# A change to a kernel

A Trainium2 kernel in Tile. Each change is traced through the code before it is run; then its result is given, and at the end why.

## The inputs

From the reference program:

~~~python
D_MODEL = 2048
BATCH = 1
SEQ = 1024
DEPTH = 1
GRID_W = 64
CTX_LEN = 256
N_MIXERS = 2
N_HEADS = 16
HEAD_DIM = D_MODEL // N_HEADS
NA_MAX_ROWS = 8
NA_COLS = 16
CONV_WIDTH = 3
N_EXPERTS = 16
EC_FACTOR = 2
D_FF_EXPERT = D_MODEL // 2
N_MOD = 6
RMS_EPS = 1e-6
NEG_INF = -1e30
N_CONV_LAYERS = (DEPTH + N_MIXERS - 1) // N_MIXERS
N_NA_LAYERS = DEPTH // N_MIXERS
kernel_name = "hybrid_shortconv_natten_ecmoe_dit"
_drawn_inputs = setup_inputs
def setup_inputs(seed: int = 0) -> dict:
    key = jax.random.key(seed)
    ks = jax.random.split(key, 20)
    D, F, E = D_MODEL, D_FF_EXPERT, N_EXPERTS
    nrm = jax.random.normal
    return {
        'x': nrm(ks[0], (BATCH, SEQ, D), jnp.float32),
        'c': nrm(ks[1], (BATCH, D), jnp.float32),
        'ctx': nrm(ks[2], (BATCH, CTX_LEN, D), jnp.float32),
        'c_ctx': nrm(ks[3], (D,), jnp.float32),
        'w_ada': nrm(ks[4], (DEPTH, D, N_MOD * D), jnp.float32) * (0.5 * D ** -0.5),
        'b_ada': nrm(ks[5], (DEPTH, N_MOD * D), jnp.float32) * 0.01,
        'norm_g': 1.0 + 0.02 * nrm(ks[6], (DEPTH, 2, D), jnp.float32),
        'conv_w_in': nrm(ks[7], (N_CONV_LAYERS, D, 3 * D), jnp.float32) * D ** -0.5,
        'conv_w': nrm(ks[8], (N_CONV_LAYERS, CONV_WIDTH, D), jnp.float32) * CONV_WIDTH ** -0.5,
        'conv_w_out': nrm(ks[9], (N_CONV_LAYERS, D, D), jnp.float32) * D ** -0.5,
        'attn_w_qkv': nrm(ks[10], (N_NA_LAYERS, D, 3 * D), jnp.float32) * D ** -0.5,
        'attn_w_out': nrm(ks[11], (N_NA_LAYERS, D, D), jnp.float32) * D ** -0.5,
        'attn_rpb': 0.1 * nrm(ks[12], (N_NA_LAYERS, N_HEADS, 2 * NA_MAX_ROWS - 1, 2 * NA_COLS - 1), jnp.float32),
        'w_router': nrm(ks[13], (DEPTH, D, E), jnp.float32) * D ** -0.5,
        'w1': nrm(ks[14], (DEPTH, E, D, F), jnp.float32) * D ** -0.5,
        'w3': nrm(ks[15], (DEPTH, E, D, F), jnp.float32) * D ** -0.5,
        'w2': nrm(ks[16], (DEPTH, E, F, D), jnp.float32) * F ** -0.5,
        'final_g': 1.0 + 0.02 * nrm(ks[17], (D,), jnp.float32),
    }
def setup_inputs(seed=0):
    import zlib
    import numpy as np
    out = dict(_drawn_inputs(seed))
    spreads = {}
    factors = {'b_ada': 3.645, 'norm_g': 3.933, 'final_g': 2.823}
    for name, (base, spread) in spreads.items():
        noise = np.random.default_rng([zlib.crc32(name.encode()), seed]).standard_normal(out[name].shape)
        drawn = base * np.exp(spread * noise) if base else spread * noise
        out[name] = __import__('jax').numpy.asarray(drawn.astype(out[name].dtype))
    for name, factor in factors.items():
        out[name] = (out[name] * factor).astype(out[name].dtype)
    return out
~~~

## The kernel

This version passes the check below. Parts that the changes do not touch are left out, as marked.

~~~python
from contextlib import ExitStack
import concourse.bass as bass
import concourse.tile as tile
from concourse import mybir
from concourse._compat import with_exitstack
F32 = mybir.dt.float32
F32R = mybir.dt.float32r
BF16 = mybir.dt.bfloat16
I32 = mybir.dt.int32
AF = mybir.ActivationFunctionType
OP = mybir.AluOpType
AX = mybir.AxisListType
P = 128
N = 1024
D = 2048
E = 16
F = 1024
CAP = 128
NC_ = N // P
KD = D // P
KF = F // P
EPS = 1e-6
NSLOT = 41
def dram(t, offset, *dims):
    return bass.AP(tensor=t.tensor, offset=t.offset + offset, ap=[list(d) for d in dims])
@with_exitstack
def hybrid_layer(ctx: ExitStack, tc: tile.TileContext, x, c, w_ada, b_ada, norm_g, w_in, w_conv, w_out,
# ... lines 28 to 31 left out
    consts = ctx.enter_context(tc.tile_pool(name="consts", bufs=1))
    slots = ctx.enter_context(tc.tile_pool(name="slots", bufs=NSLOT))
    scratch = ctx.enter_context(tc.tile_pool(name="scratch", bufs=1, space=bass.MemoryType.DRAM))
    psum = ctx.enter_context(tc.tile_pool(name="psum", bufs=2, space=bass.MemoryType.PSUM))
    ctx.enter_context(tc.manual_schedule())
    def slot(dtype=F32, name="s"):
        return slots.tile([P, 1024], dtype, name=name, tag="s")
    def acc_bank():
        return psum.tile([P, 512], F32, name="acc", tag="acc", bufs=6)
    def tr_bank():
        return psum.tile([P, 512], F32, name="tr", tag="tr", bufs=2)
    mm = nc.tensor.matmul
    def v3(t, b=128):
        return t.rearrange("p (a b) -> p a b", b=b)
    def split(raw, hi=None, lo=None):
        hi = slot(F32R, "hi") if hi is None else hi
        lo = slot(F32R, "lo") if lo is None else lo
        nc.scalar.copy(hi, raw)
        nc.vector.tensor_sub(lo, raw, hi.bitcast(F32))
        return hi, lo
    def rsqrt(y, v, t):
        nc.scalar.activation(y, v, AF.Sqrt)
        nc.vector.reciprocal(y, y)
        nc.vector.tensor_mul(t, y, y)
        nc.vector.tensor_mul(t, t, v)
        nc.vector.tensor_scalar(t, t, -0.5, 1.5, op0=OP.mult, op1=OP.add)
        nc.vector.tensor_mul(y, y, t)
    ident = consts.tile([P, P], F32, name="ident")
    iot = consts.tile([P, P], F32, name="iot")
    nc.gpsimd.iota(iot, pattern=[[1, P]], base=0, channel_multiplier=-1, allow_small_or_imprecise_dtypes=True)
    nc.vector.tensor_scalar(ident, iot, 0.0, None, op0=OP.is_equal)
    before = consts.tile([P, P], BF16, name="before")
    nc.vector.tensor_scalar(before, iot, 0.0, None, op0=OP.is_gt)
    ones_b = consts.tile([P, P], BF16, name="ones_b")
    nc.vector.memset(ones_b, 1.0)
    ones = consts.tile([P, 1], F32, name="ones")
# ... lines 68 to 72 left out
    rows = slot(name="rows")[:, :P]
    nc.scalar.dma_start(rows[0:16], dram(c, 0, [P, 16], [1, P]))
    nc.scalar.dma_start(rows[16:48], dram(norm_g, 0, [P, 32], [1, P]))
    nc.scalar.dma_start(rows[48:96], dram(w_conv, 0, [P, 48], [1, P]))
    nc.scalar.dma_start(rows[96:128], dram(b_ada, 0, [P, 32], [1, P]))
    xcol = []
    for j in range(KD):
        t = slot(name="xcol")
        nc.sync.dma_start(v3(t), dram(x, j * P, [D, P], [P * D, NC_], [1, P]))
        xcol.append(t)
    wr = consts.tile([P, KD, E], F32, name="wr")
    nc.scalar.dma_start(wr, dram(w_router, 0, [E, P], [P * E, KD], [1, E]))
    ps = tr_bank()
    nc.tensor.transpose(ps[:, :P], rows, ident)
    cols = consts.tile([P, P], F32, name="cols")
    nc.vector.tensor_copy(cols, ps[:, :P])
    silu_c = consts.tile([P, KD], F32, name="silu_c")
    nc.scalar.activation(silu_c, cols[:, 0:16], AF.Silu)
    ng1, ng2 = cols[:, 16:32], cols[:, 32:48]
    ba1 = cols[:, 96:112]
    nc.vector.tensor_scalar(cols[:, 112:128], cols[:, 112:128], 1.0, None, op0=OP.add)
    ba2 = cols[:, 112:128]
    def wc(i, j):
        return cols[:, 48 + 16 * i + j:49 + 16 * i + j]
    G1 = consts.tile([P, KD], F32, name="G1")
    S1 = consts.tile([P, KD], F32, name="S1")
    G2 = consts.tile([P, KD], F32, name="G2")
# ... lines 100 to 116 stand in the diff
        col = (2, 1, 0)[part] * D + j * P
# ... lines 118 to 125 stand in the diff
        t = slot(name="xT")
        for b in range(2):
            ps = tr_bank()
            for i in range(4):
                nc.tensor.transpose(ps[:, i * P:(i + 1) * P], xcol[j][:, (4 * b + i) * P:(4 * b + i + 1) * P], ident)
# ... lines 131 to 137 stand in the diff
        nc.vector.tensor_reduce(ss[:, j], v3(sq), axis=AX.X, op=OP.add)
        xcol[j] = None
    st = consts.tile([P, 3, NC_], F32, name="st")
    nc.vector.tensor_reduce(st[:, 0], ss.rearrange("p j c -> p c j"), axis=AX.X, op=OP.add)
    nc.vector.tensor_scalar(st[:, 1], st[:, 0], 1.0 / D, EPS, op0=OP.mult, op1=OP.add)
    rsqrt(st[:, 0], st[:, 1], st[:, 2])
    rrow = slot(name="rrow")
    for b in range(2):
        ps = tr_bank()
        for i in range(4):
            nc.tensor.transpose(ps[:, i * P:(i + 1) * P],
                                st[:, 0, 4 * b + i:4 * b + i + 1].to_broadcast([P, P]), ident)
        nc.scalar.copy(rrow[:, b * 512:(b + 1) * 512], ps)
    for j in range(KD):
        nc.gpsimd.tensor_tensor(xT_t[j], xT_t[j], rrow, op=OP.mult)
    raws, whl = {}, {}
    hhi, hlo = [None] * KD, [None] * KD
    def win_split(h):
        whl[h] = split(raws.pop(h))
    def conv_in_mm(banks, h, k8, first, last):
# ... lines 158 to 160 left out
        for i, (w, hh) in enumerate(((ws, hhi[k]), (ws, hlo[k]), (wl, hhi[k]))):
            for b in range(2):
                mm(banks[b], w, hh[:, b * 512:(b + 1) * 512], start=first and i == 0, stop=last and i == 2)
    banks = {n: [acc_bank(), acc_bank()] for n in range(3)}
    def conv_k(k):
        for n in range(3):
            conv_in_mm(banks[n], 2 * n + k // 8, k % 8, k == 0, k == KD - 1)
    def ada1_dve(i):
        g, q = divmod(i, 4)
        acc = ada1_acc[g]
        for kk in range(3):
            k = 4 * q + kk
            for m in range(2):
                w = v3(ada1_raw[i][m], 256)[:, kk]
                if k == 0:
                    nc.vector.tensor_scalar(acc[:, m], w, silu_c[:, k:k + 1], None, op0=OP.mult)
                else:
                    nc.vector.scalar_tensor_tensor(acc[:, m], w, silu_c[:, k:k + 1], acc[:, m],
                                                   op0=OP.mult, op1=OP.add)
    ada1_ps = {}
    def ada1_pe(i):
        g, q = divmod(i, 4)
        if q == 0:
            ada1_ps[g] = tr_bank()
        ps = ada1_ps[g]
        k = 4 * q + 3
        for m in range(2):
            w = v3(ada1_raw[i][m], 256)[:, 3]
            for b in range(2):
                mm(ps[:, 2 * m + b:2 * m + b + 1], w[:, b * P:(b + 1) * P], silu_c[:, k:k + 1],
                   start=q == 0 and m == 0 and b == 0, stop=False, skip_group_check=True)
    def hT(j):
        th = slot(name="hT")
        hi, lo = slot(F32R, "hi"), slot(F32R, "lo")
        nc.scalar.activation(hi, xT_t[j], AF.Identity, bias=S1[:, j:j + 1], scale=G1[:, j:j + 1])
        nc.scalar.activation(th, xT_t[j], AF.Identity, bias=S1[:, j:j + 1], scale=G1[:, j:j + 1])
        xT_t[j] = None
        hhi[j], hlo[j] = hi, lo
        return lambda: nc.vector.tensor_sub(lo, th, hi.bitcast(F32))
# ... lines 200 to 213 stand in the diff
                    win_split(2 * n)
# ... lines 215 to 240 stand in the diff
    ada_raw, ada_acc = {}, {}
    def ada_load(i):
        if i >= len(ada_loads):
            return
        u, kk = ada_loads[i]
        m, q = ada_units[u]
        col = m * D + q * 512
        if kk == 0:
            a = wp.tile([P, 512], F32, name="ada_acc")
            nc.gpsimd.memset(a, 0.0)
            nc.gpsimd.dma_start(a[0:1], dram(b_ada, col, [512, 1], [1, 512]))
            ada_acc[u] = a
        t = w4("ada_raw").rearrange("p (a b) -> p a b", b=512)
        nc.sync.dma_start(t, dram(w_ada, kk * 2 * P * 6 * D + col, [6 * D, P], [P * 6 * D, 2], [1, 512]))
        ada_raw[i] = t
    def ada_use(i):
# ... lines 257 to 260 left out
        t, a = ada_raw.pop(i), ada_acc[u]
        for r in range(2):
            k = 2 * kk + r
            nc.vector.scalar_tensor_tensor(a, t[:, r], silu_c[:, k:k + 1], a, op0=OP.mult, op1=OP.add)
        if kk < 7:
            return
        ps = tr_bank()
# ... lines 268 to 272 left out
        else:
# ... lines 274 to 278 left out
            else:
                nc.vector.scalar_tensor_tensor(G2[:, s], ps[:, :4], 1.0, ng2[:, s], op0=OP.add, op1=OP.mult)
    zd = scratch.tile([KD, P, N], F32, name="zd")
    conv = {}
    def evac(n):
        j, part = divmod(n, 3)
        bk = banks.pop(n)
        if part == 0:
            u = w4("u")
            for b in range(2):
                nc.scalar.copy(u[:, b * 512:(b + 1) * 512], bk[b])
            conv[j] = u
        elif part == 1:
            u = conv[j]
            for b in range(2):
                s = slice(b * 512, (b + 1) * 512)
                nc.vector.tensor_mul(u[:, s], bk[b], u[:, s])
            t = w4("cv")
            nc.vector.tensor_scalar(t, u, wc(1, j), None, op0=OP.mult)
            nc.vector.scalar_tensor_tensor(t[:, 1:], u[:, :N - 1], wc(0, j), t[:, 1:], op0=OP.mult, op1=OP.add)
            nc.vector.scalar_tensor_tensor(t[:, :N - 1], u[:, 1:], wc(2, j), t[:, :N - 1], op0=OP.mult, op1=OP.add)
            conv[j] = t
        else:
            t = conv.pop(j)
            for b in range(2):
                s = slice(b * 512, (b + 1) * 512)
                nc.vector.tensor_mul(t[:, s], bk[b], t[:, s])
# ... lines 306 to 320 stand in the diff
        i = wo_n[0]
        if i >= len(wo_seq):
            return
        pt, q, kp = wo_seq[i]
        t = slot(name="woraw")
        nc.sync.dma_start(v3(t, 512), dram(w_out, 2 * kp * P * D + q * 512, [D, P], [P * D, 2], [1, 512]))
        wraw[i] = t
        wo_n[0] += 1
    def wo_split():
        i = wo_n[1]
        if i >= len(wo_seq):
# ... lines 332 to 349 stand in the diff
        pre.append((lambda kp=kp: z_load(0, kp)))
        if kp:
            pre.append((lambda kp=kp: z_split(0, kp - 1)))
        if kp in (1, 2, 3, 4):
            pre.append(wo_load)
        if kp in (4, 5):
            pre.append(wo_split)
    pre.append(lambda: z_split(0, 6))
    pre.append(lambda: x_load(0, 0))
    LAST = NH - 2
    na = 0
    for i in range(2):
        ada_load(na + i)
    for h in range(6, NH):
        n, half = divmod(h, 2)
        if h + LA < NH:
            raws[h + LA] = load_win(h + LA)
        for _ in range(2):
# ... lines 368 to 372 left out
        if half == 0:
            banks[n] = [acc_bank(), acc_bank()]
        for k8 in range(8):
            conv_in_mm(banks[n], h, k8, half == 0 and k8 == 0, half == 1 and k8 == 7)
            if h >= LAST:
                for _ in range(2):
                    if pre:
                        pre.pop(0)()
        whl.pop(h)
        if half:
            evac(n)
    while pre:
        pre.pop(0)()
    z_load(0, 7)
    work.close()
    mp = ctx.enter_context(tc.tile_pool(name="moe", bufs=2))
    p2 = ctx.enter_context(ExitStack())
    big = p2.enter_context(tc.tile_pool(name="big", bufs=2))
    wrp = consts.tile([P, KD, E], F32, name="wrp")
    nc.vector.tensor_tensor(wrp, wr, G2[:, :, None].to_broadcast([P, KD, E]), op=OP.mult)
    ps = tr_bank()
    for k in range(KD):
        mm(ps[:, :E], S2[:, k:k + 1].to_broadcast([P, P]), wr[:, k], start=k == 0, stop=k == KD - 1)
    rbias = consts.tile([P, E], F32, name="rbias")
    nc.vector.tensor_copy(rbias, ps[:, :E])
    g1b = big.tile([P, D], F32, name="g1b", bufs=1)
# ... lines 399 to 409 stand in the diff
        mm(bank, zl[:, zs], wh[:, ws], start=False, stop=k == KD - 1)
    ss2 = consts.tile([P, NC_, 4], F32, name="ss2")
    r2 = consts.tile([P, NC_], F32, name="r2")
    aff = consts.tile([P, NC_, E], F32, name="aff")
# ... lines 414 to 421 stand in the diff
        nc.vector.tensor_mul(t, bank, g1b[:, q * 512:(q + 1) * 512])
        xq = xblock(ch, q)
# ... lines 424 to 437 stand in the diff
        for i in range(4):
            nc.tensor.transpose(ps[:, i * P:(i + 1) * P], xq[:, i * P:(i + 1) * P], ident)
        xT = big.tile([P, 512], F32, name="x1T")
# ... lines 441 to 453 stand in the diff
            out_logits(*log_todo.pop(0))
# ... lines 455 to 466 stand in the diff
        nc.scalar.activation(lg, lg, AF.Exp, accum_out=sm[:, 3:4])
        nc.vector.reciprocal(sm[:, 3:4], sm[:, 3:4])
        nc.vector.tensor_scalar(aff[:, ch], lg, sm[:, 3:4], None, op0=OP.mult)
    def wo_ready(key):
        while key not in wo:
# ... lines 472 to 487 stand in the diff
                        z_split(0, 7)
# ... lines 489 to 513 stand in the diff
        for k in range(KD):
            chunks.append((w1, e * D * F + k * P * F, F, k in NAT))
            chunks.append((w3, e * D * F + k * P * F, F, k in NAT))
    def down_chunks(e):
        for hf in range(2):
            for k in range(KF):
                chunks.append((w2, e * F * D + k * P * D + hf * 1024, D, False))
    NAT = (1, 3, 5, 7)
    up_chunks(0)
    for e in range(1, E):
        up_chunks(e)
        down_chunks(e - 1)
    down_chunks(E - 1)
# ... lines 527 to 529 left out
    nload = [0]
    nsplit = [0]
    def c_load():
        i = nload[0]
        if i >= len(chunks):
            return
        src, off, stride, _ = chunks[i]
        t = slot(name="craw")
        nc.sync.dma_start(t, dram(src, off, [stride, P], [1, 1024]))
        craw[i] = t
        nload[0] += 1
    def c_split():
        i = nsplit[0]
        if i >= len(chunks):
            return
        if not is_nat(i):
            chl[i] = split(craw.pop(i))
        nsplit[0] += 1
    rows_e, rank_ps, rank_n = {}, {}, {}
    def rank_rows(e, c0, c1):
        if c0 == 0:
            rows_e[e] = slot(name="arow")
        for b in range(c0 // 4, (c1 + 3) // 4):
            lo, hi = max(c0, 4 * b), min(c1, 4 * b + 4)
            ps = tr_bank()
            for ch in range(lo, hi):
                nc.tensor.transpose(ps[:, (ch - 4 * b) * P:(ch - 4 * b + 1) * P],
                                    aff[:, ch, e:e + 1].to_broadcast([P, P]), ident)
            nc.scalar.copy(rows_e[e][:, lo * P:hi * P], ps[:, (lo - 4 * b) * P:(hi - 4 * b) * P])
    def rank_part(e, src, t0, t1):
        if e not in rank_ps:
            rank_ps[e] = acc_bank()
            rank_n[e] = 0
        ps, row = rank_ps[e], rows_e[e]
        a = aff[:, src, e:e + 1]
        g = mp.tile([P, N + P], BF16, name="cmp")
        m = min(max(src + 1, t0), t1)
        if m > t0:
            nc.vector.tensor_scalar(g[:, t0 * P:m * P], row[:, t0 * P:m * P], a, None, op0=OP.is_lt)
        if t1 > m:
            nc.vector.tensor_scalar(g[:, m * P:t1 * P], row[:, m * P:t1 * P], a, None, op0=OP.is_le)
        own = t0 <= src < t1
        if own:
            nc.vector.scalar_tensor_tensor(g[:, N:], row[:, src * P:(src + 1) * P], a, before,
                                           op0=OP.is_equal, op1=OP.mult)
        todo_mm = [(t, g[:, t * P:(t + 1) * P]) for t in range(t0, t1)]
        if own:
            todo_mm.append((src, g[:, N:]))
        def count():
            for t, w in todo_mm:
                mm(ps[:, t:t + 1], w, ones_b[:, :1], start=rank_n[e] == 0, stop=True, skip_group_check=True)
                rank_n[e] += 1
        rank_todo.append(count)
    rank_todo = []
# ... lines 584 to 644 stand in the diff
    def gather(e):
        idx = info[e][1]
        g = rowsbuf()
        nc.gpsimd.indirect_dma_start(out=g, out_offset=None, in_=x1d[:, :],
                                     in_offset=bass.IndirectOffsetOnAxis(ap=idx[:, :1], axis=0))
# ... lines 650 to 658 stand in the diff
        g = xg[e]
        ps = tr_bank()
# ... lines 661 to 666 stand in the diff
            nc.scalar.activation(t[:, s], ps[:, i * P:(i + 1) * P], AF.Identity, bias=S2[:, k:k + 1],
                                 scale=G2[:, k:k + 1])
        s = slice((b % 2) * 512, (b % 2 + 1) * 512)
        split(t[:, s], hi[:, s], lo[:, s])
    def use_chunk(i, banks, sf, sh, sl, first, last):
        if is_nat(i):
            w = craw.pop(i)
            for b in range(2):
                mm(banks[b], sf, w[:, b * 512:(b + 1) * 512], start=first, stop=last)
            return
        wh, wl = chl.pop(i)
        for w, a, f, l in ((wh, sh, first, False), (wl, sh, False, False), (wh, sl, False, last)):
            for b in range(2):
                mm(banks[b], a, w[:, b * 512:(b + 1) * 512], start=f, stop=l)
    hmid, hT2 = {}, {}
    def gate_up(e, ab, ub):
        hm = slot(name="hm")
        for b in range(2):
            s = slice(b * 512, (b + 1) * 512)
            nc.scalar.activation(hm[:, s], ab[b], AF.Silu)
            nc.vector.tensor_mul(hm[:, s], ub[b], hm[:, s])
        hmid[e] = hm
    def hid_part(e, b):
        if b == 0:
            hT2[e] = (slot(F32R, "hh"), slot(F32R, "hl"))
        hh, hl = hT2[e]
        hm = hmid[e]
        ps = tr_bank()
        for i in range(4):
            nc.tensor.transpose(ps[:, i * P:(i + 1) * P], hm[:, (4 * b + i) * P:(4 * b + i + 1) * P], ident)
        s = slice(b * 512, (b + 1) * 512)
# ... lines 698 to 704 stand in the diff
        while nsplit[0] <= min(i + SL, len(chunks) - 1):
            c_split()
        if nload[0] - i < K:
            c_load()
        return i
    def seg_up(e, hooks):
        ab = [acc_bank() for _ in range(2)]
        ub = [acc_bank() for _ in range(2)]
        for k in range(KD):
            t, xh, xl = xe[e][k // 8]
            s = slice((k % 8) * P, (k % 8 + 1) * P)
            for bk in (ab, ub):
                use_chunk(next_chunk(), bk, t[:, s], xh[:, s], xl[:, s], k == 0, k == KD - 1)
            for f in hooks.get(k, ()):
                f()
        xe.pop(e)
        gate_up(e, ab, ub)
    def seg_down(e, hooks, emit):
        hh, hl = hT2[e]
        for hf in range(2):
            yb = [acc_bank() for _ in range(2)]
            for k in range(KF):
                s = slice(k * P, (k + 1) * P)
                use_chunk(next_chunk(), yb, None, hh[:, s], hl[:, s], k == 0, k == KF - 1)
                for f in hooks.get(8 * hf + k, ()):
                    f()
            emit(hf, yb)
        hT2.pop(e)
# ... lines 733 to 750 stand in the diff
    fin = ctx.enter_context(tc.tile_pool(name="fin", bufs=1))
    g2b = fin.tile([P, D], F32, name="g2b")
# ... lines 753 to 760 stand in the diff
            h[0].append(lambda: rank_rows(e, 0, NC_))
            for k in range(NC_ + 1):
                h[k].append(rank_flush)
                if k < NC_:
                    h[k].append(lambda k=k: rank_part(e, k, 0, NC_))
            h[9] += [lambda: select(e), lambda: gather(e)]
# ... lines 767 to 772 stand in the diff
    h = up_hooks(2)
    h[2].append(lambda: hid_part(0, 0))
    h[3].append(lambda: hid_part(0, 1))
    seg_up(1, h)
    for e in range(E - 2):
        h = {k: [] for k in range(16)}
        h[3].append(lambda: hid_part(e + 1, 0))
        h[4].append(lambda: hid_part(e + 1, 1))
        for b in range(4):
            h[7 + 2 * b].append(lambda b=b: xe_part(e + 2, b))
        down_scatter(e, h)
        seg_up(e + 2, up_hooks(e + 3))
    L = E - 1
    oht = slot(F32R, "oht")
    h = {k: [] for k in range(16)}
    h[3].append(lambda: hid_part(L, 0))
    h[4].append(lambda: hid_part(L, 1))
# ... lines 790 to 796 stand in the diff
    down_scatter(L - 1, h)
    fg = [slot(name="fg") for _ in range(2)]
    for hf in range(2):
        nc.scalar.dma_start(fg[hf], dram(final_g, hf * 1024, [0, P], [1, 1024]))
    res = {}
    def res_load(ch):
        res[ch] = [slot(name="fin") for _ in range(2)]
        for hf in range(2):
            nc.sync.dma_start(res[ch][hf], accd[ch * P:(ch + 1) * P, hf * 1024:(hf + 1) * 1024])
    sf = consts.tile([P, NC_, 8], F32, name="sf")
    y = rowsbuf()
    yhl = {}
    def combine(ch, hf):
        yh, yl = yhl[hf]
        o = oht[:, ch * P:(ch + 1) * P]
        bk = [acc_bank() for _ in range(2)]
        for b in range(2):
            s = slice(b * 512, (b + 1) * 512)
            mm(bk[b], o, yh[:, s], start=True, stop=False)
            mm(bk[b], o, yl[:, s], start=False, stop=True)
        t = res[ch][hf]
        for b in range(2):
            s = slice(b * 512, (b + 1) * 512)
            nc.vector.tensor_add(t[:, s], bk[b], t[:, s])
        sq = slot(name="sq")
        nc.scalar.activation(sq, t, AF.Square, accum_out=sf[:, ch, hf:hf + 1])
    def last_emit(hf, yb):
        y_evac(L, y, hf, yb)
        yhl[hf] = split(y[:, hf * 1024:(hf + 1) * 1024])
    h = {k: [] for k in range(16)}
    for ch in range(NC_):
# ... lines 828 to 843 stand in the diff
    import numpy as np
    import concourse.bacc as bacc
    from concourse.bass_utils import run_bass_kernel_spmd
    nc = bacc.Bacc("TRN2", target_bir_lowering=False, num_devices=1)
    arrays, args = {}, []
    for name in _INS:
        a = np.ascontiguousarray(inputs[name])
        arrays[name] = a
        args.append(nc.dram_tensor(name, a.shape, mybir.dt.from_np(a.dtype), kind="ExternalInput").ap())
    o = nc.dram_tensor("out", (1, N, D), F32, kind="ExternalOutput").ap()
# ... lines 854 to 857 left out
~~~

## The check

Each version is built for the chip and then run in the instruction-level simulator with its race detector on. The run must end, and the outputs must be finite and agree with the reference within bounds. A version can fail by a data race, a semaphore race, a deadlock, NaN or inf, wrong values, a read of memory that it has not written, or a refusal by the build. The simulator fills memory that was never written with NaN and refuses most reads of bytes that still belong to an earlier tile. Tile gives a tile its slot at its first write; tiles of one tag take their slots in the order in which the code first writes them, while other ready work may be reordered; a deadlock over slots is found when the kernel is built.

## Change 1, to the kernel above

~~~diff
--- before.py
+++ after.py
@@ -100,17 +100,18 @@
     S2 = consts.tile([P, KD], F32, name="S2")
     def w4(name):
         return wp.tile([P, 1024], F32, name=name, tag="w4", bufs=6)
-    ada1_acc, ada1_raw = {}, {}
-    def load_ada1(i):
-        if i >= 32:
-            return
-        g, q = divmod(i, 4)
-        ada1_raw[i] = []
-        for m in range(2):
-            t = w4("wa")
-            nc.sync.dma_start(v3(t, 256), dram(w_ada, q * 4 * P * 6 * D + m * D + g * 256,
-                                               [6 * D, P], [P * 6 * D, 4], [1, 256]))
-            ada1_raw[i].append(t)
+    ada1_acc, ada1_raw, ada1_n = {}, {}, [0]
+    def load_ada1(upto):
+        while ada1_n[0] < min(upto, 32):
+            i = ada1_n[0]
+            g, q = divmod(i, 4)
+            ada1_raw[i] = []
+            for m in range(2):
+                t = slot(name="wa") if m and i < 16 else w4("wa")
+                nc.sync.dma_start(v3(t, 256), dram(w_ada, q * 4 * P * 6 * D + m * D + g * 256,
+                                                   [6 * D, P], [P * 6 * D, 4], [1, 256]))
+                ada1_raw[i].append(t)
+            ada1_n[0] += 1
     def load_win(h):
         n, half = divmod(h, 2)
         j, part = divmod(n, 3)
@@ -118,8 +119,7 @@
         t = slot(name="wraw")
         nc.sync.dma_start(v3(t), dram(w_in, half * 8 * P * 3 * D + col, [3 * D, P], [P * 3 * D, 8], [1, P]))
         return t
-    for i in range(3):
-        load_ada1(i)
+    load_ada1(6)
     ss = consts.tile([P, KD, NC_], F32, name="ss")
     xT_t = []
     for j in range(KD):
@@ -131,7 +131,7 @@
             nc.scalar.copy(t[:, b * 512:(b + 1) * 512], ps)
         xT_t.append(t)
         sq = slot(name="sq")
-        if j % 3 == 2:
+        if j % 2 == 1:
             nc.scalar.activation(sq, xcol[j], AF.Square)
         else:
             nc.gpsimd.tensor_tensor(sq, xcol[j], xcol[j], op=OP.mult)
@@ -200,14 +200,23 @@
     for n in range(3):
         raws[2 * n] = load_win(2 * n)
     lo_todo = []
+    def ada1_finish(g):
+        ps = ada1_ps.pop(g)
+        d2 = slice(2 * g, 2 * g + 2)
+        nc.vector.tensor_add(S1[:, d2], ps[:, 0:2], ba1[:, d2])
+        nc.vector.tensor_add(G1[:, d2], ps[:, 2:4], ba2[:, d2])
+        nc.vector.tensor_mul(G1[:, d2], G1[:, d2], ng1[:, d2])
+        lo_todo.extend([hT(2 * g), hT(2 * g + 1)])
     for g in range(8):
         ada1_acc[g] = wp.tile([P, 2, 256], F32, name="ada_acc")
         for q in range(4):
             i = 4 * g + q
             ada1_dve(i)
             ada1_pe(i)
-            load_ada1(i + 3)
-            if lo_todo and q < 2:
+            load_ada1(i + (7 if i < 12 else 4))
+            if q == 0 and g:
+                ada1_finish(g - 1)
+            if q in (1, 2) and lo_todo:
                 lo_todo.pop(0)()
             if g == 1 and q == 0:
                 for n in range(3):
@@ -215,26 +224,24 @@
             if g == 5 and q == 0:
                 for n in range(3):
                     win_split(2 * n + 1)
-            if g and q in (1, 2):
-                conv_k(2 * (g - 1) + q - 1)
-                if 2 * (g - 1) + q - 1 == 7:
+            if g and q in (2, 3):
+                k = 2 * (g - 1) + q - 2
+                conv_k(k)
+                if k == 7:
                     for n in range(3):
                         whl.pop(2 * n)
                         raws[2 * n + 1] = load_win(2 * n + 1)
-        acc, ps = ada1_acc.pop(g), ada1_ps.pop(g)
+        acc, ps = ada1_acc.pop(g), ada1_ps[g]
         for m in range(2):
             for b in range(2):
                 mm(ps[:, 2 * m + b:2 * m + b + 1], acc[:, m, b * P:(b + 1) * P], ones, start=False, stop=True,
                    skip_group_check=True)
-        d2 = slice(2 * g, 2 * g + 2)
-        nc.vector.tensor_add(S1[:, d2], ps[:, 0:2], ba1[:, d2])
-        nc.vector.tensor_add(G1[:, d2], ps[:, 2:4], ba2[:, d2])
-        nc.vector.tensor_mul(G1[:, d2], G1[:, d2], ng1[:, d2])
-        lo_todo += [hT(2 * g), hT(2 * g + 1)]
-    for f in lo_todo:
-        f()
-    conv_k(14)
-    conv_k(15)
+    ada1_finish(7)
+    for h in range(6, 9):
+        raws[h] = load_win(h)
+    for k in (14, 15):
+        lo_todo.pop(0)()
+        conv_k(k)
     mods = scratch.tile([2, D], F32, name="mods")
     ada_units = [(m, q) for m in (2, 3, 4, 5) for q in range(4)]
     ada_loads = [(u, kk) for u in range(len(ada_units)) for kk in range(8)]
@@ -306,15 +313,16 @@
             nc.gpsimd.dma_start(zd[j], t)
     NH = 96
     LA = 4
-    for h in range(6, 6 + LA):
-        raws[h] = load_win(h)
     for n in range(3):
         whl.pop(2 * n + 1)
+    for h in range(9, 6 + LA):
+        raws[h] = load_win(h)
     win_split(6)
     win_split(7)
     for n in range(3):
         evac(n)
-    wo_seq = [(pt, q, kp) for pt in range(2) for q in range(4) for kp in range(8)]
+    PARTS = ((0, 3), (3, 3), (6, 2))
+    wo_seq = [(pt, q, kp) for pt in range(3) for q in range(4) for kp in range(8)]
     wraw, wo, zraw, zhl, xq_t = {}, {}, {}, {}, {}
     wo_n = [0, 0]
     def wo_load():
@@ -332,18 +340,25 @@
             return
         wo[wo_seq[i]] = split(wraw.pop(i))
         wo_n[1] += 1
-    def z_load(pt, kp):
-        t = slot(name="zraw")
-        nc.sync.dma_start(v3(t, 512),
-                          zd[2 * kp:2 * kp + 2, :, pt * 512:(pt + 1) * 512].rearrange("k p t -> p k t"))
-        zraw[pt, kp] = t
-    def z_split(pt, kp):
-        zhl[pt, kp] = split(zraw.pop((pt, kp)))
+    def zk(pt):
+        return 1024 // (PARTS[pt][1] * P)
+    def z_load(pt, i):
+        c0, n = PARTS[pt]
+        t = slot(name="zraw")[:, :zk(pt) * n * P]
+        nc.sync.dma_start(v3(t, n * P), zd[i * zk(pt):(i + 1) * zk(pt), :, c0 * P:(c0 + n) * P]
+                          .rearrange("k p t -> p k t"))
+        zraw[pt, i] = t
+    def z_split(pt, i):
+        raw = zraw.pop((pt, i))
+        w = zk(pt) * PARTS[pt][1] * P
+        zhl[pt, i] = split(raw, slot(F32R, "hi")[:, :w], slot(F32R, "lo")[:, :w])
     def x_load(pt, q):
+        c0, n = PARTS[pt]
         xq_t[pt, q] = []
-        for i in range(2):
-            t = slot(name="xq")
-            nc.sync.dma_start(v3(t, 512), dram(x, (pt * 4 + 2 * i) * P * D + q * 512, [D, P], [P * D, 2], [1, 512]))
+        for i in range(0, n, 2):
+            m = min(2, n - i)
+            t = slot(name="xq")[:, :m * 512]
+            nc.sync.dma_start(v3(t, 512), dram(x, (c0 + i) * P * D + q * 512, [D, P], [P * D, m], [1, 512]))
             xq_t[pt, q].append(t)
     pre = []
     for kp in range(7):
@@ -399,11 +414,11 @@
     nc.gpsimd.dma_start(g1b, mods[0:1].to_broadcast([P, D]))
     x1d = scratch.tile([N, D], F32, name="x1d")
     accd = scratch.tile([N, D], F32, name="accd")
-    def out_mm(bank, ch, q, k):
-        pt, i = divmod(ch, 4)
-        zh, zl = zhl[pt, k // 2]
+    def out_mm(bank, pt, i, q, k):
+        kz, n = zk(pt), PARTS[pt][1]
+        zh, zl = zhl[pt, k // kz]
         wh, wl = wo[pt, q, k // 2]
-        zs = slice((k % 2) * 512 + i * P, (k % 2) * 512 + (i + 1) * P)
+        zs = slice((k % kz) * n * P + i * P, (k % kz) * n * P + (i + 1) * P)
         ws = slice((k % 2) * 512, (k % 2 + 1) * 512)
         mm(bank, zh[:, zs], wh[:, ws], start=k == 0, stop=False)
         mm(bank, zh[:, zs], wl[:, ws], start=False, stop=False)
@@ -414,8 +429,11 @@
     lg = consts.tile([P, E], F32, name="lg")
     sm = consts.tile([P, 4], F32, name="sm")
     lbank = {}
+    def part_of(ch):
+        pt = 0 if ch < 3 else 1 if ch < 6 else 2
+        return pt, ch - PARTS[pt][0]
     def xblock(ch, q):
-        pt, i = divmod(ch, 4)
+        pt, i = part_of(ch)
         return xq_t[pt, q][i // 2][:, (i % 2) * 512:(i % 2 + 1) * 512]
     def out_evac(bank, ch, q):
         t = big.tile([P, 512], F32, name="tmp")
@@ -424,14 +442,13 @@
         nc.vector.tensor_add(xq, t, xq)
         nc.scalar.activation(t, xq, AF.Square, accum_out=ss2[:, ch, q:q + 1])
     def x1_store(pt, q):
-        for i in range(2):
-            for dst in (x1d, accd):
-                r0 = (pt * 4 + 2 * i) * P
-                nc.gpsimd.dma_start(dst[r0:r0 + 2 * P, q * 512:(q + 1) * 512].rearrange("(c p) d -> p c d", p=P),
-                                    v3(xq_t[pt, q][i], 512))
-    def x1_store_one(ch, q):
+        c0, n = PARTS[pt]
         for dst in (x1d, accd):
-            nc.gpsimd.dma_start(dst[ch * P:(ch + 1) * P, q * 512:(q + 1) * 512], xblock(ch, q))
+            for i in range(0, n, 2):
+                m = min(2, n - i)
+                r0 = (c0 + i) * P
+                nc.gpsimd.dma_start(dst[r0:r0 + m * P, q * 512:(q + 1) * 512].rearrange("(c p) d -> p c d", p=P),
+                                    v3(xq_t[pt, q][i // 2], 512))
     def out_transpose(ch, q):
         xq = xblock(ch, q)
         ps = tr_bank()
@@ -441,13 +458,13 @@
         nc.scalar.copy(xT, ps)
         return xT
     def out_logits(ch, q, xT):
-        pt, i0 = divmod(ch, 4)
+        pt, i0 = part_of(ch)
         if pt not in lbank:
             lbank[pt] = acc_bank()
         for i in range(4):
             k = 4 * q + i
             mm(lbank[pt][:, i0 * E:(i0 + 1) * E], xT[:, i * P:(i + 1) * P], wrp[:, k],
-               start=ch % 4 == 0 and k == 0, stop=k == KD - 1, skip_group_check=True)
+               start=i0 == 0 and k == 0, stop=k == KD - 1, skip_group_check=True)
     log_todo = []
     def router_step():
         if log_todo:
@@ -455,12 +472,14 @@
         if todo:
             t = todo.pop(0)
             log_todo.append((*t, out_transpose(*t)))
+    warm = consts.tile([P, 1], F32, name="warm")
     def softmax(ch):
-        pt, i0 = divmod(ch, 4)
+        pt, i0 = part_of(ch)
         r = r2[:, ch:ch + 1]
         nc.vector.tensor_reduce(sm[:, 0:1], ss2[:, ch], axis=AX.X, op=OP.add)
         nc.vector.tensor_scalar(sm[:, 0:1], sm[:, 0:1], 1.0 / D, EPS, op0=OP.mult, op1=OP.add)
         rsqrt(r, sm[:, 0:1], sm[:, 1:2])
+        nc.scalar.activation(warm, ones, AF.Exp)
         nc.vector.scalar_tensor_tensor(lg, lbank[pt][:, i0 * E:(i0 + 1) * E], r, rbias, op0=OP.mult, op1=OP.add)
         nc.vector.tensor_reduce(sm[:, 2:3], lg, axis=AX.X, op=OP.max)
         nc.vector.tensor_scalar(lg, lg, sm[:, 2:3], None, op0=OP.subtract)
@@ -472,16 +491,17 @@
             wo_load()
             wo_split()
     todo = []
-    pt1 = []
-    for pt in range(2):
+    h2 = {}
+    def out_part(pt, hooks):
+        c0, n = PARTS[pt]
+        kz = zk(pt)
         for q in range(4):
             if q < 3:
                 x_load(pt, q + 1)
-            elif pt == 0:
-                x_load(1, 0)
-            if pt == 1 and q == 3:
-                break
-            bk = [acc_bank() for _ in range(4)]
+            elif pt < 2:
+                x_load(pt + 1, 0)
+            bk = [acc_bank() for _ in range(n)]
+            nz = [0, 0]
             for k in range(KD):
                 if k % 2 == 0:
                     if pt == 0 and q == 0 and k == 14:
@@ -489,25 +509,31 @@
                     wo_ready((pt, q, k // 2))
                     wo_load()
                     wo_split()
-                for i in range(4):
-                    out_mm(bk[i], 4 * pt + i, q, k)
-                if k % 3 == 2:
+                for i in range(n):
+                    out_mm(bk[i], pt, i, q, k)
+                if k % 3 == 2 or k == 15:
                     router_step()
                 if k % 2 == 1:
                     wo.pop((pt, q, k // 2))
-                    if pt == 0 and q == 3:
-                        zhl.pop((0, k // 2))
-                        z_load(1, k // 2)
-                        if k > 1:
-                            z_split(1, k // 2 - 1)
-            if pt == 0 and q == 3:
-                z_split(1, 7)
-            if pt == 1 and q == 0:
-                for i in range(4):
-                    softmax(i)
-            for i in range(4):
-                out_evac(bk[i], 4 * pt + i, q)
-                todo.append((4 * pt + i, q))
+                if q == 3 and k % kz == kz - 1:
+                    zhl.pop((pt, k // kz))
+                    if pt < 2:
+                        nn = KD // zk(pt + 1)
+                        while nz[0] < nn and nz[0] * (KD // kz) <= (k // kz) * nn:
+                            if nz[0] > nz[1]:
+                                z_split(pt + 1, nz[1])
+                                nz[1] += 1
+                            z_load(pt + 1, nz[0])
+                            nz[0] += 1
+                for f in hooks.get((q, k), ()):
+                    f()
+            if q == 3 and pt < 2:
+                while nz[1] < KD // zk(pt + 1):
+                    z_split(pt + 1, nz[1])
+                    nz[1] += 1
+            for i in range(n):
+                out_evac(bk[i], c0 + i, q)
+                todo.append((c0 + i, q))
             x1_store(pt, q)
     chunks = []
     def up_chunks(e):
@@ -584,61 +610,58 @@
     def rank_flush():
         while rank_todo:
             rank_todo.pop(0)()
-    K = 20
-    for i in range(4):
-        ch = 4 + i
-        bank = acc_bank()
-        for k in range(KD):
-            if i == 0 and k % 2 == 0:
-                wo_ready((1, 3, k // 2))
-                wo_load()
-                wo_split()
-            out_mm(bank, ch, 3, k)
-            if k in (2, 3, 5, 8, 11) if i == 0 else k in (2, 4):
-                router_step()
-                if i and k == 4:
-                    softmax(ch - 1)
-            if i == 3 and k == 5:
-                rank_rows(0, 0, 7)
-            if i == 3 and k >= 6:
-                rank_flush()
-                if k - 6 < 7:
-                    rank_part(0, k - 6, 0, 7)
-            if i == 3 and k % 2 == 1:
-                wo.pop((1, 3, k // 2))
-                zhl.pop((1, k // 2))
-                for _ in range(3):
-                    if nload[0] < K:
-                        c_load()
-        out_evac(bank, ch, 3)
-        x1_store_one(ch, 3)
-        todo.append((ch, 3))
-    router_step()
-    router_step()
+    K0, K1, K, SL = 5, 22, 20, 3
+    def prefetch(n, limit):
+        for _ in range(n):
+            if nload[0] < limit:
+                c_load()
+    out_part(0, {})
+    hooks = {(0, 9): [lambda: softmax(0), lambda: softmax(1), lambda: softmax(2)]}
+    for q in range(3):
+        hooks[q, 12] = [lambda: prefetch(2, K0)]
+    out_part(1, hooks)
+    hooks = {(0, 9): [lambda: softmax(3), lambda: softmax(4), lambda: softmax(5)],
+             (1, 0): [lambda: rank_rows(0, 0, 6)]}
+    for c_ in range(6):
+        hooks.setdefault((1, 2 * c_ + 2), []).append(lambda c_=c_: rank_part(0, c_, 0, 6))
+        hooks.setdefault((1, 2 * c_ + 4), []).insert(0, rank_flush)
+    for q in range(4):
+        for k in range(1, 16, 2):
+            hooks.setdefault((q, k), []).append(lambda q=q, k=k: prefetch(1 if k % 4 == 3 else q // 3,
+                                                                         K1 + max(0, 2 * (4 * q + k // 4 - 12))))
+    out_part(2, hooks)
+    for _ in range(SL):
+        c_split()
+    while todo or log_todo:
+        router_step()
+    softmax(6)
     softmax(7)
-    while nload[0] < K:
+    while nload[0] < K1 + 8:
         c_load()
-    aux = consts.tile([P, NC_, E, 3], F32, name="aux")
+    aux = consts.tile([P, NC_, E, 6], F32R, name="aux")
     tok = consts.tile([P, NC_], F32, name="tok")
     nc.gpsimd.iota(tok, pattern=[[P, NC_]], base=0, channel_multiplier=1, allow_small_or_imprecise_dtypes=True)
     nc.gpsimd.tensor_copy(aux[:, :, :, 0], tok[:, :, None].to_broadcast([P, NC_, E]))
-    nc.gpsimd.tensor_copy(aux[:, :, :, 1], aff)
-    nc.gpsimd.tensor_copy(aux[:, :, :, 2], r2[:, :, None].to_broadcast([P, NC_, E]))
+    nc.gpsimd.tensor_copy(aux[:, :, :, 5], tok[:, :, None].to_broadcast([P, NC_, E]))
+    for i, v in ((1, aff), (3, r2[:, :, None].to_broadcast([P, NC_, E]))):
+        nc.gpsimd.tensor_copy(aux[:, :, :, i], v)
+        nc.gpsimd.tensor_tensor(aux[:, :, :, i + 1], v, aux[:, :, :, i].bitcast(F32), op=OP.subtract)
     info, xg, oh_t = {}, {}, {}
     def select(e):
         pos = mp.tile([P, NC_], F32, name="pos")
         nc.vector.tensor_copy(pos, rank_ps.pop(e)[:, :NC_])
-        oh = slot(name="oh")
+        oh = slot(F32R, "oh")
         oh_t[e] = oh
         nc.vector.tensor_tensor(v3(oh), slot_ids[:, None, :].to_broadcast([P, NC_, P]),
                                 pos[:, :, None].to_broadcast([P, NC_, P]), op=OP.is_equal)
         ps = tr_bank()
         for k in range(NC_):
-            mm(ps[:, :3], oh[:, k * P:(k + 1) * P], aux[:, k, e], start=k == 0, stop=k == NC_ - 1)
+            mm(ps[:, :6], oh[:, k * P:(k + 1) * P], aux[:, k, e], start=k == 0, stop=k == NC_ - 1)
         inf = mp.tile([P, 4], F32, name="inf", bufs=4)
-        nc.vector.tensor_copy(inf[:, :3], ps[:, :3])
         idx = mp.tile([P, 1], I32, name="idx", bufs=4)
-        nc.vector.tensor_copy(idx, inf[:, 0:1])
+        nc.vector.tensor_copy(idx, ps[:, 0:1])
+        nc.vector.tensor_copy(inf[:, 0:2], ps[:, 2:5:2])
+        nc.vector.tensor_add(inf[:, 2:4], ps[:, 1:4:2], inf[:, 0:2])
         info[e] = (inf, idx)
     def rowsbuf():
         return fin.tile([P, D], F32, name="rowsbuf", bufs=2)
@@ -650,9 +673,9 @@
         xg[e] = g
     def gathered(e):
         g = xg[e]
-        nc.vector.tensor_scalar(g, g, info[e][0][:, 2:3], None, op0=OP.mult)
+        nc.vector.tensor_scalar(g, g, info[e][0][:, 3:4], None, op0=OP.mult)
     xe = {}
-    def xe_part(e, b):
+    def xe_part(e, b, quick=False):
         if b == 0:
             xe[e] = [[slot(name="xe"), slot(F32R, "hi"), slot(F32R, "lo")] for _ in range(2)]
         t, hi, lo = xe[e][b // 2]
@@ -661,6 +684,17 @@
         for i in range(4):
             k = 4 * b + i
             nc.tensor.transpose(ps[:, i * P:(i + 1) * P], g[:, k * P:(k + 1) * P], ident)
+        s = slice((b % 2) * 512, (b % 2 + 1) * 512)
+        if quick:
+            for i in range(4):
+                k = 4 * b + i
+                sk = slice((k % 8) * P, (k % 8 + 1) * P)
+                nc.scalar.activation(hi[:, sk], ps[:, i * P:(i + 1) * P], AF.Identity, bias=S2[:, k:k + 1],
+                                     scale=G2[:, k:k + 1])
+                nc.vector.tensor_scalar(t[:, sk], ps[:, i * P:(i + 1) * P], G2[:, k:k + 1], S2[:, k:k + 1],
+                                        op0=OP.mult, op1=OP.add)
+            nc.vector.tensor_sub(lo[:, s], t[:, s], hi[:, s].bitcast(F32))
+            return
         for i in range(4):
             k = 4 * b + i
             s = slice((k % 8) * P, (k % 8 + 1) * P)
@@ -698,7 +732,6 @@
         nc.scalar.copy(hh[:, s], ps)
         nc.vector.tensor_sub(hl[:, s], ps, hh[:, s].bitcast(F32))
     step = [0]
-    SL = 3
     def next_chunk():
         i = step[0]
         step[0] += 1
@@ -733,18 +766,19 @@
     def y_evac(e, y, hf, yb):
         for b in range(2):
             s = slice(hf * 1024 + b * 512, hf * 1024 + (b + 1) * 512)
-            nc.vector.scalar_tensor_tensor(y[:, s], yb[b], info[e][0][:, 1:2], g2b[:, s], op0=OP.mult, op1=OP.mult)
+            nc.vector.scalar_tensor_tensor(y[:, s], yb[b], info[e][0][:, 2:3], g2b[:, s], op0=OP.mult, op1=OP.mult)
     def down_scatter(e, hooks):
         y = rowsbuf()
         seg_down(e, hooks, lambda hf, yb: y_evac(e, y, hf, yb))
         nc.gpsimd.indirect_dma_start(out=accd[:, :],
                                      out_offset=bass.IndirectOffsetOnAxis(ap=info[e][1][:, :1], axis=0),
                                      in_=y, in_offset=None, compute_op=OP.add)
-    rank_rows(0, 7, 8)
-    rank_part(0, 7, 0, 8)
+    rank_rows(0, 6, 8)
+    for c_ in (6, 7):
+        rank_part(0, c_, 0, 8)
     rank_flush()
-    for c_ in range(7):
-        rank_part(0, c_, 7, 8)
+    for c_ in range(6):
+        rank_part(0, c_, 6, 8)
         rank_flush()
     select(0)
     p2.close()
@@ -753,8 +787,8 @@
     gather(0)
     nc.gpsimd.dma_start(g2b, mods[1:2].to_broadcast([P, D]))
     gathered(0)
-    for b in range(4):
-        xe_part(0, b)
+    for b in range(2):
+        xe_part(0, b, True)
     def up_hooks(e):
         h = {k: [] for k in range(KD)}
         if e < E:
@@ -767,6 +801,8 @@
             h[14].append(lambda: gathered(e))
         return h
     h = up_hooks(1)
+    h[0].insert(0, lambda: xe_part(0, 2, True))
+    h[1].insert(0, lambda: xe_part(0, 3, True))
     seg_up(0, h)
     for b in range(4):
         xe_part(1, b)
@@ -790,7 +826,7 @@
     def oht_part(b):
         ps = tr_bank()
         for i in range(4):
-            nc.tensor.transpose(ps[:, i * P:(i + 1) * P], oh_t[L][:, (4 * b + i) * P:(4 * b + i + 1) * P], ident)
+            nc.tensor.transpose(ps[:, i * P:(i + 1) * P], oh_t[L][:, (4 * b + i) * P:(4 * b + i + 1) * P].bitcast(F32), ident)
         nc.scalar.copy(oht[:, b * 512:(b + 1) * 512], ps)
     h[6].append(lambda: oht_part(0))
     h[7].append(lambda: oht_part(1))
@@ -828,16 +864,26 @@
         h[ch].append(lambda ch=ch: res_load(ch))
         h[8 + ch].append(lambda ch=ch: combine(ch, 0))
     seg_down(L, h, last_emit)
+    def finish(c0):
+        f = sf[:, c0:c0 + 2]
+        nc.vector.tensor_add(f[:, :, 2], f[:, :, 0], f[:, :, 1])
+        nc.vector.tensor_scalar(f[:, :, 2], f[:, :, 2], 1.0 / D, EPS, op0=OP.mult, op1=OP.add)
+        rsqrt(f[:, :, 3], f[:, :, 2], f[:, :, 4])
+        for ch in (c0, c0 + 1):
+            r = sf[:, ch, 3:4]
+            for hf in range(2):
+                t = res[ch][hf]
+                if hf and ch % 2:
+                    nc.scalar.activation(t, t, AF.Copy, scale=r)
+                    nc.gpsimd.tensor_tensor(t, t, fg[hf], op=OP.mult)
+                else:
+                    nc.vector.scalar_tensor_tensor(t, t, r, fg[hf], op0=OP.mult, op1=OP.mult)
+                nc.sync.dma_start(out[ch * P:(ch + 1) * P, hf * 1024:(hf + 1) * 1024], t)
     for ch in range(NC_):
         combine(ch, 1)
-        f = sf[:, ch]
-        nc.vector.tensor_add(f[:, 2:3], f[:, 0:1], f[:, 1:2])
-        nc.vector.tensor_scalar(f[:, 2:3], f[:, 2:3], 1.0 / D, EPS, op0=OP.mult, op1=OP.add)
-        rsqrt(f[:, 3:4], f[:, 2:3], f[:, 4:5])
-        for hf in range(2):
-            t = res[ch][hf]
-            nc.vector.scalar_tensor_tensor(t, t, f[:, 3:4], fg[hf], op0=OP.mult, op1=OP.mult)
-            nc.sync.dma_start(out[ch * P:(ch + 1) * P, hf * 1024:(hf + 1) * 1024], t)
+        if ch % 2 and ch > 1:
+            finish(ch - 3)
+    finish(NC_ - 2)
 _INS = ["x", "c", "w_ada", "b_ada", "norm_g", "conv_w_in", "conv_w", "conv_w_out", "w_router", "w1", "w3", "w2",
         "final_g"]
 def kernel(**inputs):
~~~

### Trace

1. Hunks in order, facts only.
   - `load_ada1(upto)`: pairs of `wa` tiles. For i < 16 the second comes from tag "s" (41 slots), otherwise both come from "w4" (6). Six pairs are loaded before the transposes.
   - `sq`: every second `j` squares on the scalar engine.
   - Modulation loop: `ada1_finish(g - 1)` moves into the next group's q = 0, `conv_k` moves to q = 2, 3, and the tail loads `raws[6..8]` before the last two `lo` subtractions.
   - `zk`, `z_load`, `z_split`, `x_load`: the 1024 rows split into parts of 3, 3 and 2 chunks.
   - `out_mm`, `x1_store`, `out_logits`, `softmax`: `PARTS` or `part_of` indexing, and a `warm` Exp.
   - `out_part(pt, hooks)` replaces the two-part loop; banks `bk` number 3, 3, 2.
   - Ranking and prefetch move into hooks; `aux` becomes F32R with 6 columns, and `inf` has new columns.
   - `xe_part(..., quick)`, split 2 + 2 around `seg_up(0)`; `oh` bitcast for the transpose; `finish(c0)` for chunk pairs.

2. Can the "w4" pool block? After use 0, pairs 1..5 hold five and pair 6 takes the sixth. At i = 10, `load_ada1(17)` loads pair 16, which takes two: pairs 11..15 hold five, so its second tile waits for pair 11. At i = 11, pair 17 waits for pairs 12 and 13. Those pairs are loaded already, and `ada1_dve(11..13)` needs no later sync DMA. These are waits without a cycle.

3. Are the two `tr` banks enough for `ada1_ps`? At g, q = 0, `ada1_pe` opens bank g while bank g-1 is live; `ada1_finish(g - 1)` then reads and frees g-1. At most two are live, and no other `tr_bank()` call is printed in that loop.

4. Is each `hT` product ready for `conv_k`? At group g, q = 0 queues chunks 2g-2 and 2g-1. q = 1 runs the first subtraction, q = 2 runs the second and then `conv_k(2g-2)`, and q = 3 runs `conv_k(2g-1)`. For g = 1 these are chunks 0 and 1, for g = 4 they are 6 and 7, for g = 7 they are 12 and 13. Each `lo` is written before it is read.

5. The tail of the same loop, in code order: `ada1_finish(7)` calls `hT(14)` and `hT(15)`, whose two activations each write `hi` and `th`; `lo` is only written by the returned lambda. Next comes `for h in range(6, 9): raws[h] = load_win(h)`, three DMA writes to new `wraw` tiles. Only then does `lo_todo.pop(0)()` write `lo` 14. Do 41 slots of tag "s" hold that? Tiles live when `lo` 14 asks for a slot:
   - `hi` 0..15: 16, all read by `conv_in_mm` up to h = 95.
   - `lo` 0..13: 14, equally long-lived.
   - `th` 14 and 15: 2, each read by its pending subtraction.
   - `whl[1]`, `whl[3]`, `whl[5]`: 6, split at g = 5. `conv_k(14)` and `conv_k(15)` still read them, and they are popped only after that.
   - `wraw` 6, 7, 8: 3, read later by the window splits.
   The sum is 16 + 14 + 2 + 6 + 3 = 41 = `NSLOT`. `lo` 14 is the 42nd.

6. Can anything else be counted as freed, or is something counted twice? The even `whl` pairs are already excluded, having been popped at k = 7. `wraw` 1, 3, 5 ended with their splits. `xT` 14 and 15 end with the activations of `hT`. `rows`, `xcol`, `sq`, `rrow` and the "s" `wa` tiles (i < 16) have all had their last reader. No printed line shortens the lives of the 41.

7. Which of the 41 could be freed first? `th` 14 is freed by `tensor_sub(lo, th, ...)`, which itself waits for the slot of `lo`. `th` 15 waits for `lo` 15, a later first write of the same tag. The odd `whl` tiles wait for `conv_k(14)`, which reads `hlo[14]`. `wraw` 6 waits for `win_split(6)`, whose own `hi` is a "s" tile first written after `lo` 14. `hi` and the finished `lo` tiles wait for later convolutions behind all this. Every exit passes through `lo` 14. First writes of one tag keep code order, so the three loads cannot slip behind it. The cycle closes without depending on timing.

8. Cross-check against the passing order: both subtractions ran before `conv_k(14)` and before any load of h = 6..9. The peak was 16 + 16 + 6, plus up to 2 `th`, so 40. The four later loads could wait for the odd `whl` tiles, freed by `conv_k(15)`, which needed no further slot. Moving three loads forward is what adds the missing slots.

9. Further on, `softmax` timing. Part 0, q = 3 leaves `todo` with (0,3), (1,3), (2,3). In part 1, q = 0, `router_step` runs at k = 2 (transpose of chunk 0), k = 5 (logits 0, transpose 1), k = 8 (logits 1, transpose 2) and k = 11 (logits 2). The hook `(0, 9)` runs `softmax(2)` at k = 9, before the logits of (2,3) are added. Chunk 2 would get 12 of 16 blocks, and chunk 5 likewise in part 2. That would be finite but wrong routing, a second fault.

10. The select matmul. `ps` columns are token, aff hi, aff lo, r2 hi, r2 lo, token. `ps[:, 2:5:2]` takes 2 and 4, and `ps[:, 1:4:2]` takes 1 and 3, so `inf` 2 is the affinity and 3 is `r2`. The readers `2:3` and `3:4` agree. `tensor_add` has one PSUM and one SBUF input, within the one-PSUM-input rule of the Trainium skill's PSUM page. `aux` is written by GpSimd in SBUF only.

11. Ranking coverage: sources 0..5 for targets 0..5, sources 6 and 7 for targets 0..7, then sources 0..5 for targets 6 and 7. All 64 pairs occur once. Two `cmp` tiles precede one flush, and `mp` has `bufs=2`.

12. The tail `finish(0)` runs at ch = 3, then `finish(2)` and `finish(4)`, and `finish(6)` runs last; each reads `sf` columns written by both combines of its pair.

13. Weighing: the slot cycle in steps 5 to 7 holds on every schedule and is found while the kernel is built, so it is met before any number exists. The early softmax would give wrong values only if the build got that far. The forecast is a deadlock over tag "s" at `lo` 14.

Verdict before the run: it deadlocks (chance of passing: 3 in 100).

### Result

The version deadlocked.

~~~text
DeadlockException: Deadlock detected!
Tile lo_1327 (needed by I-1341, InstTensorTensor from kernel.py::199) is waiting for a slot of tag 's' of pool 'slots' (bufs=41); all of that tag's slots are held by hT_1325, hT_1330, hi_1003, hi_1008, hi_1012, hi_1016, hi_1020, hi_1128, hi_1133, hi_1241, hi_1246, hi_1326, hi_1331, hi_545, hi_550, hi_670, hi_675, hi_779, hi_784, hi_884, hi_889, lo_1004, lo_1009, lo_1013, lo_1017, lo_1021, lo_1129, lo_1134, lo_1242, lo_1247, lo_546, lo_551, lo_671, lo_676, lo_780, lo_785, lo_885, lo_890, wraw_1335, wraw_1337, wraw_1339.
If the tiles on a line above must be live at the same time, raise bufs= for their tag or give some of them another tag.
  line 900, in kernel: with tile.TileContext(nc) as tc:
~~~

## Trying a fix

Steps 5 to 7 found it: `lo_1327` is `lo` 14, `wraw_1335`, `wraw_1337` and `wraw_1339` are windows 6 to 8, and `hT_1325`, `hT_1330` await their subtractions. Step 9 names a second fault: softmax of chunks 2 and 5 needs the logits step at `k` = 11.

~~~diff
--- before.py
+++ after.py
@@ -238,9 +238,9 @@
                    skip_group_check=True)
     ada1_finish(7)
-    for h in range(6, 9):
-        raws[h] = load_win(h)
     for k in (14, 15):
         lo_todo.pop(0)()
         conv_k(k)
+    for h in range(6, 9):
+        raws[h] = load_win(h)
     mods = scratch.tile([2, D], F32, name="mods")
     ada_units = [(m, q) for m in (2, 3, 4, 5) for q in range(4)]
@@ -617,9 +617,9 @@
                 c_load()
     out_part(0, {})
-    hooks = {(0, 9): [lambda: softmax(0), lambda: softmax(1), lambda: softmax(2)]}
+    hooks = {(0, 11): [lambda: softmax(0), lambda: softmax(1), lambda: softmax(2)]}
     for q in range(3):
         hooks[q, 12] = [lambda: prefetch(2, K0)]
     out_part(1, hooks)
-    hooks = {(0, 9): [lambda: softmax(3), lambda: softmax(4), lambda: softmax(5)],
+    hooks = {(0, 11): [lambda: softmax(3), lambda: softmax(4), lambda: softmax(5)],
              (1, 0): [lambda: rank_rows(0, 0, 6)]}
     for c_ in range(6):
~~~

Without the three loads, `lo` 14 and `lo` 15 each find 38 tiles live and take the 39th slot. The loads then reach exactly 41, and window 9 waits only for odd `whl` tiles already read. At `k` = 11 the router step precedes the hooks, and key `(0, 11)` does not collide with the prefetch at `(0, 12)`. Part 2 peaks near 37 slots. The remaining risk is a fault in the rewritten ranking, selection or tail. Chance of passing: 82 in 100.

The patched version passed the check.

The run confirms both edits together; the patched version was not run on a chip. The patch cures the fault for the check: no tile waits in a cycle any more. It gives up placing the loads of windows 6 to 8 ahead of `conv_k(14)` in the code. Placed after both subtractions but before that call, the loads would also fit: 16 + 16 + 6 + 3 = 41. The softmax hooks were not tested alone.

## Why change 1 failed

The deciding rule is that tiles of one tag take their slots at their first writes, in code order. The check states it. Before the change, `for f in lo_todo: f()` ran ahead of the loads of windows 6 to 9, so none of those loads could take a slot that a pending `lo` needed.

The second fault has its own rule: a read that needs the finished sum of an accumulator must follow, in code order, the last matmul that adds to it. Tile orders the accesses that the code writes; it does not move a read behind a matmul written after it.

On a chip. The build stops while the instructions are being ordered, so no program exists and nothing reaches a chip.

The trace in hindsight. Steps 5 to 7 decided it: 16 + 14 + 2 + 6 + 3 = 41. Step 8's 40 is a bound for the older order up to the two subtractions; the loads of windows 6 to 8 can then fill all 41 slots there too. Step 1 is loose on `xe_part`: its last two parts run inside `seg_up(0)`, from the hooks at k = 0 and k = 1.

The first run settles the slot question. The build stopped before any values existed, so step 9's second fault, the early `softmax(2)` and `softmax(5)`, was never run by itself. By the code it stands, and the patched version no longer has it.

To carry over. When loads move ahead of a pending write that shares their slot tag, count every tile of that tag live at that write. If they fill all the slots, check that at least one holder's last reader can run without that write.
